# A change to a kernel

A Trainium2 kernel in Tile for eight cores. Each change is traced through the code before it is run; then its result is given, and at the end why.

## The inputs

From the reference program:

~~~python
D_MODEL = 1024
BATCH = 1
SEQ = 2048
DEPTH = 1
CHUNK = 64
SB_BLOCK = 128
EPS = 1e-6
DN_HEADS = 4
DN_DK = 128
DN_DV = 128
DN_CONV = 4
SB_HEADS = 8
SB_DH = 64
DN_WIDTH = DN_HEADS * DN_DV
SB_WIDTH = SB_HEADS * SB_DH
N_BRANCH = 2
A_QKV1 = 2 * DN_HEADS * DN_DK + DN_WIDTH
A_Z1 = A_QKV1 + DN_WIDTH
A_B1 = A_Z1 + DN_HEADS
A_A1 = A_B1 + DN_HEADS
B_QKV1 = A_A1 + 3 * SB_WIDTH
B_Z1 = B_QKV1 + SB_WIDTH
G1 = B_Z1 + N_BRANCH * D_MODEL
PROJ_WIDTH = G1
kernel_name = 'hybrid_deltanet_stickbreaking_gated_merge'
_drawn_inputs = setup_float32
def setup_float32(seed: int = 0) -> dict:
    key = jax.random.key(0)
    ks = jax.random.split(key, 14)
    f32 = jnp.float32
    nl = DEPTH
    nrm = jax.random.normal
    x = nrm(ks[0], (BATCH, SEQ, D_MODEL), f32)
    norm_gain = 1.0 + 0.02 * nrm(ks[1], (nl, D_MODEL), f32)
    w_in = nrm(ks[2], (nl, D_MODEL, PROJ_WIDTH), f32) * D_MODEL ** -0.5
    b_gate = 0.02 * nrm(ks[3], (nl, N_BRANCH * D_MODEL), f32)
    conv_w = nrm(ks[4], (nl, DN_CONV, A_QKV1), f32) * DN_CONV ** -0.5
    a_log = jnp.log(jax.random.uniform(ks[5], (nl, DN_HEADS), f32, minval=1.0, maxval=16.0))
    dt = jnp.exp(jax.random.uniform(ks[6], (nl, DN_HEADS), f32,
                                    minval=math.log(1e-3), maxval=math.log(1e-1)))
    dt_bias = dt + jnp.log(-jnp.expm1(-dt))
    dn_out_gain = 1.0 + 0.02 * nrm(ks[7], (nl, DN_DV), f32)
    sb_q_gain = 1.0 + 0.02 * nrm(ks[8], (nl, SB_DH), f32)
    sb_k_gain = 1.0 + 0.02 * nrm(ks[9], (nl, SB_DH), f32)
    w_up_a = nrm(ks[10], (nl, DN_WIDTH, D_MODEL), f32) * DN_WIDTH ** -0.5
    w_up_b = nrm(ks[11], (nl, SB_WIDTH, D_MODEL), f32) * SB_WIDTH ** -0.5
    w_out = nrm(ks[12], (nl, D_MODEL, D_MODEL), f32) * D_MODEL ** -0.5
    return {'x': x, 'norm_gain': norm_gain, 'w_in': w_in, 'b_gate': b_gate, 'conv_w': conv_w,
            'a_log': a_log, 'dt_bias': dt_bias, 'dn_out_gain': dn_out_gain,
            'sb_q_gain': sb_q_gain, 'sb_k_gain': sb_k_gain, 'w_up_a': w_up_a,
            'w_up_b': w_up_b, 'w_out': w_out}
def setup_float32(seed=0):
    import zlib
    import numpy as np
    out = dict(_drawn_inputs(seed))
    spreads = {}
    factors = {'norm_gain': 4.413,
     'b_gate': 8.0,
     'a_log': 2.764,
     'dn_out_gain': 8.0,
     'sb_q_gain': 8.0,
     'sb_k_gain': 8.0}
    for name, (base, spread) in spreads.items():
        noise = np.random.default_rng([zlib.crc32(name.encode()), seed]).standard_normal(out[name].shape)
        drawn = base * np.exp(spread * noise) if base else spread * noise
        out[name] = __import__('jax').numpy.asarray(drawn.astype(out[name].dtype))
    for name, factor in factors.items():
        out[name] = (out[name] * factor).astype(out[name].dtype)
    return out
def setup_inputs():
    return {k: jnp.asarray(v).astype(jnp.bfloat16) for k, v in setup_float32(0).items()}
~~~

## The kernel

This version passes the check below. Parts that the changes do not touch are left out, as marked.

~~~python
import numpy as np
import ml_dtypes
import concourse.bass as bass
from concourse import mybir
from concourse.libnrt import (
    TRN2_NUM_CORES_PER_NODE as NODE,
    PhysicalAddress,
    get_dma_mask_from_physical,
    logical_to_physical_core_id,
)
BF = mybir.dt.bfloat16
F32 = mybir.dt.float32
A = mybir.ActivationFunctionType
OP = mybir.AluOpType
AX = mybir.AxisListType
GROUPS = [list(range(8))]
S, D = 2048, 1024
NT = 8
CB = 2056
CG = 4104
def input_shard_spec():
    return {"x": (None, ("core_a", "core_b", "hbm"), None)}
# ... lines 23 to 47 left out
def kernel(tc, ins, outs):
    nc = tc.nc
    PSUM = bass.MemoryType.PSUM
# ... lines 51 to 60 left out
    with contextlib.ExitStack() as es:
        P = es.enter_context(tc.tile_pool(name="big", bufs=1))
        W = es.enter_context(tc.tile_pool(name="work", bufs=2))
        PG = es.enter_context(tc.tile_pool(name="pg", bufs=3, space=PSUM))
        PB = es.enter_context(tc.tile_pool(name="pb", bufs=2, space=PSUM))
        PA = es.enter_context(tc.tile_pool(name="pa", bufs=2, space=PSUM))
        PT = es.enter_context(tc.tile_pool(name="pt", bufs=1, space=PSUM))
        early = contextlib.ExitStack()
        E = early.enter_context(tc.tile_pool(name="early", bufs=1))
        late = []
        EARLY = {"u", "wgT", "wgR", "wsT", "wsR", "dg", "prm", "tbb", "sqn", "actqk", "kbt", "dec", "qn"}
        LATE = {"rb", "oas", "wfin"}
        def t1(shape, dt, name):
            pool = E if name in EARLY else late[0] if name in LATE else P
            return pool.tile(shape, dt, name=name)
        def g3():
            return PG.tile([128, 4, 128], F32, name="g3", tag="pg")
# ... lines 78 to 82 left out
        C = {k: cbt[:, o:o + n] for k, (o, n) in off.items()}
        ident = C["ident"]
        W2 = w_in[0]
        def wcols(start, n):
            return W2[:, bass.ds(start, n)].rearrange("(k p) c -> p k c", p=128)
# ... lines 88 to 92 left out
        alb = t1([128, 2], BF, "alb")
        dng = t1([128, 128], BF, "dng")
        wgT = t1([128, 8, 384], BF, "wgT")
        wgR = t1([128, 8, 136], BF, "wgR")
# ... lines 97 to 121 left out
        xn = E.tile([128, 2, D], BF, name="xn", tag="e4")
# ... lines 123 to 125 left out
        ppn = PA.tile([128, 8], BF, name="ppn", tag="pa")
# ... lines 127 to 129 left out
        for t in range(2):
# ... lines 131 to 134 left out
            pt = PG.tile([128, 8, 128], BF, name="ptr", tag="pg")
# ... lines 136 to 138 left out
        xa = [P.tile([128, 8, 8, 128], BF, name="xa%d" % t, tag="xa%d" % t) for t in range(2)]
# ... lines 140 to 143 left out
        ppf = PA.tile([128, 128], BF, name="ppf", tag="pa")
        nc.tensor.transpose(ppf[:], prm[:], ident)
        nc.vector.tensor_copy(pf[:, 8:37], ppf[:, 8:37])
        def held(dst, src):
            one = dst
            while len(one.shape) > 2:
                one = one[:, 0]
            nc.gpsimd.tensor_copy(one[0:1, 0:1], xa[0][0:1, 0, 0, 0:1])
            nc.sync.dma_start(dst, src)
# ... lines 153 to 161 left out
        wgc = [P.tile([128, 8, 512], BF, name="wg%d" % c, tag="wg%d" % c) for c in range(4)]
# ... lines 163 to 170 left out
        for p in range(2):
            for b in range(3):
# ... lines 173 to 176 left out
                if p:
                    ph = PA.tile([128, 4], F32, name="ph", tag="pa")
# ... lines 179 to 184 left out
        cva = E.tile([128, 1024], F32, name="cva", tag="e4")
# ... lines 186 to 201 left out
        def norm(b, n):
            dst, on = ((qn, "o128"), (kn, "ones"))[b]
            sl = slice(512 * n, 512 * n + 512)
            pn = g3()
            nc.tensor.matmul(pn[:].rearrange("p a f -> p (a f)"), C[on], sqn[:, b, sl], start=True, stop=True)
            rr = W.tile([128, 512], F32, name="rr")
            nc.scalar.activation(rr[:], pn[:].rearrange("p a f -> p (a f)"), A.Ln, bias=epx[:, b:b + 1])
            nc.scalar.activation(rr[:], rr[:], A.Exp, scale=-0.5)
            (nc.vector if b else nc.gpsimd).tensor_tensor(dst[:, sl], actqk[:, b, sl], rr[:], OP.mult)
# ... lines 211 to 213 left out
        def vunit(t):
            j = t % 4
            if j == 0:
                pvs[t // 4] = PB.tile([128, 4, 128], F32, name="pv", tag="pb")
            pv = pvs[t // 4]
            for k in range(8):
                nc.tensor.matmul(pv[:, j, :], xa[t % 2][:, t // 2, k, :], wsR[:, k, :], start=(k == 0), stop=(k == 7))
            if j == 3:
                nc.vector.tensor_copy(vz[:, t - 3:t + 1, :], pv[:])
        qk = P.tile([128, S], BF, name="qk", tag="qk")
        kT = P.tile([64, S], BF, name="kT", tag="kT")
# ... lines 225 to 231 left out
        def qkproj(h, p, half):
            if half == 0:
                pqs[h, p] = PB.tile([128, 4, 128], F32, name="pq", tag="pb")
            pq = pqs[h, p]
            for k in range(4 * half, 4 * half + 4):
                nc.tensor.matmul(pq[:], wsT[:, k, :], xa[p][:, 4 * h:4 * h + 4, k, :], start=(k == 0), stop=(k == 7))
        def qkcopy(h, p):
            qr = qrs[h, p] = W.tile([128, 4, 128], F32, name="qr", bufs=4)
            nc.vector.tensor_copy(qr[:], pqs[h, p][:])
        def qksq(h, p):
            sq = qrs[h, p, "sq"] = W.tile([128, 4, 128], BF, name="sqb")
            nc.scalar.activation(sq[:], qrs[h, p][:], A.Square)
        def qkpn(h, p):
            pn = PA.tile([128, 4, 128], F32, name="pn", tag="pa")
            nc.tensor.matmul(pn[:], C["bd"], qrs[h, p, "sq"][:], start=True, stop=True)
            rr = qrs[h, p, "rr"] = W.tile([128, 4, 128], F32, name="rr")
            nc.scalar.activation(rr[:], pn[:], A.Ln, bias=epx[:, 1:2])
            nc.scalar.activation(rr[:], rr[:], A.Exp, scale=-0.5)
        def qkfin(h, p):
            dst = qkv[:, 4 * h:4 * h + 4, p, :]
            nc.vector.scalar_tensor_tensor(dst, qrs[h, p][:], qks[:, 0:1], qrs[h, p, "rr"][:], OP.mult, OP.mult)
            nc.sync.dma_start(ktv[:, 4 * h:4 * h + 4, p, :], dst[64:128])
        vp = t1([128, 16, 64], BF, "vp")
        def shifted(ps, h, stop):
            v8 = vz[:, 8 * h:8 * h + 8, 0:64]
            nc.tensor.matmul(ps[:], C["sh"], v8, start=True, stop=False)
            lo = 1 if h == 0 else 0
            nc.tensor.matmul(ps[:, lo:8, :], C["sh0"], vz[:, 8 * h + lo - 1:8 * h + 7, 0:64], start=False, stop=stop)
        def diffs(h):
            pd = PB.tile([128, 8, 64], F32, name="pd", tag="pb")
            shifted(pd, h, True)
            nc.vector.tensor_tensor(vp[:, 8 * h:8 * h + 8, :], pd[:], vz[:, 8 * h:8 * h + 8, 0:64], OP.subtract)
        zg = t1([128, NT, 128], BF, "zg")
        ba = t1([128, NT, 2], F32, "ba")
        for t0, n in ((0, 3), (3, 3), (6, 2)):
            pz = PB.tile([128, 3, 136], F32, name="pz", tag="pb")
# ... lines 268 to 272 left out
            nc.vector.tensor_copy(ba[:, t0:t0 + n, 1:2], pz[:, 0:n, bass.ds(132 + hd, 1)])
            nc.scalar.copy(zg[:, t0:t0 + n, :], pz[:, 0:n, 0:128])
            if t0 == 0:
                norm(1, 1)
        man2 = contextlib.ExitStack()
        man2.enter_context(tc.manual_schedule(engines={mybir.EngineType.PE, mybir.EngineType.DVE}))
        albf = t1([128, 2], F32, "albf")
        nc.vector.tensor_copy(albf[:], alb[:])
        negA = t1([128, 1], F32, "negA")
        nc.scalar.activation(negA[:], albf[:, 0:1], A.Exp)
        nc.vector.tensor_scalar_mul(negA[:], negA[:], -1.0)
        gg = t1([128, NT], F32, "gg")
        gx = t1([128, 2, NT], F32, "gx")
        beta = t1([128, NT], F32, "beta")
        nc.vector.tensor_scalar(gx[:, 0, :], ba[:, :, 1], albf[:, 1:2], None, OP.add)
        nc.vector.tensor_scalar_mul(gx[:, 1, :], gx[:, 0, :], -1.0)
        nc.vector.tensor_tensor(gx[:, 1, :], gx[:, 0, :], gx[:, 1, :], OP.min)
        nc.scalar.activation(gx[:, 1, :], gx[:, 1, :], A.Exp)
        nc.scalar.activation(gx[:, 1, :], gx[:, 1, :], A.Ln, bias=1.0)
        nc.vector.scalar_tensor_tensor(gg[:], gx[:, 0, :], 0.0, gx[:, 1, :], OP.max, OP.add)
        nc.vector.tensor_scalar_mul(gg[:], gg[:], negA[:, 0:1])
        nc.scalar.activation(beta[:], ba[:, :, 0], A.Exp, scale=-1.0)
        nc.vector.tensor_scalar(beta[:], beta[:], 1.0, None, OP.add)
        nc.vector.reciprocal(beta[:], beta[:])
        norm(0, 0)
        norm(0, 1)
        qkproj(0, 0, 0)
        qkproj(0, 0, 1)
        pgc = PA.tile([128, 3, NT], F32, name="pgc", tag="pa")
        nc.tensor.matmul(pgc[:, 0, :], triF, gg[:], start=True, stop=True)
        nc.tensor.matmul(pgc[:, 1, :], onesF, gg[:], start=True, stop=True)
        nc.tensor.matmul(pgc[:, 2, :], latF, gg[:], start=True, stop=True)
        tgf = E.tile([128, NT, 128], F32, name="tgf", tag="e4")
        tbb = t1([128, NT, 128], BF, "tbb")
        ngc = t1([128, NT], F32, "ngc")
        egs = t1([128, 3, NT], F32, "egs")
        bge = t1([128, NT], F32, "bge")
        b4 = [128, 4, 128]
        for n in range(2):
            tl = slice(4 * n, 4 * n + 4)
            nc.gpsimd.tensor_tensor(tbb[:, tl, :], ident.unsqueeze(1).to_broadcast(b4), beta[:, tl].unsqueeze(2).to_broadcast(b4), OP.mult)
            nc.vector.tensor_tensor(tgf[:, tl, :], triF.unsqueeze(1).to_broadcast(b4), gg[:, tl].unsqueeze(2).to_broadcast(b4), OP.mult)
            if n == 0:
                nc.vector.tensor_scalar_mul(ngc[:], pgc[:, 0, :], -1.0)
                nc.scalar.activation(egs[:], pgc[:], A.Exp)
        nc.vector.tensor_tensor(bge[:], beta[:], egs[:, 0, :], OP.mult)
        qkcopy(0, 0)
        egl = []
        dec = t1([128, NT, 128], BF, "dec")
        qd = t1([128, 1024], BF, "qd")
        kbt = t1([128, 1024], BF, "kbt")
        pgs = {}
        def dec_g(n):
            pg = pgs["g", n] = g3()
            nc.tensor.matmul(pg[:], onesF, tgf[:, 4 * n:4 * n + 4, :], start=True, stop=True)
            eg = W.tile([128, 512], BF, name="eg")
            nc.scalar.activation(eg[:], pg[:].rearrange("p a b -> p (a b)"), A.Exp)
            egl.append(eg)
            dm = W.tile([128, 4, 128], F32, name="dm", bufs=1)
            for j in range(4):
                t = 4 * n + j
                nc.vector.scalar_tensor_tensor(dm[:, j, :], pg[:, j, :], ngc[:, t:t + 1], C["neg"], OP.add, OP.add)
            nc.scalar.activation(dec[:, 4 * n:4 * n + 4, :], dm[:], A.Exp)
        def dec_b(n):
            sl = slice(512 * n, 512 * n + 512)
            pb = g3()
            nc.tensor.matmul(pb[:], C["ones"], tbb[:, 4 * n:4 * n + 4, :], start=True, stop=True)
            nc.vector.tensor_tensor(kbt[:, sl], kn[:, sl], pb[:].rearrange("p a b -> p (a b)"), OP.mult)
        MT = t1([128, NT, 128], BF, "MT")
        QK = t1([128, NT, 128], BF, "QK")
        Xc = P.tile([128, NT, 128], BF, name="Xc", tag="Xc")
        Yc = t1([128, NT, 128], BF, "Yc")
        def bc(m):
            return m.unsqueeze(1).to_broadcast([128, 4, 128])
        cls = {}
        def mask(n, l):
            cl = cls[n, l] = W.tile(b4, BF, name="cl%d" % n, bufs=3)
            (nc.vector if l < 3 else nc.gpsimd).tensor_tensor(cl[:], MT[:, 4 * n:4 * n + 4, :], bc(C["m%d" % l]), OP.mult)
        def mstart(n):
            tl = slice(4 * n, 4 * n + 4)
            pk = g3()
            for j in range(4):
                sl = slice(128 * (4 * n + j), 128 * (4 * n + j) + 128)
                nc.tensor.matmul(pk[:, j, :], kn[:, sl], kbt[:, sl], start=True, stop=True)
            nc.vector.tensor_tensor(MT[:, tl, :], pk[:], dec[:, tl, :], OP.mult)
            mask(n, 0)
            nc.vector.tensor_tensor(Yc[:, tl, :], bc(ident), cls[n, 0][:], OP.subtract)
        def mflip(n):
            tl = slice(4 * n, 4 * n + 4)
            px = PA.tile([128, 4, 128], BF, name="px", tag="pa")
            for j in range(4):
                nc.tensor.transpose(px[:, j, :], Yc[:, 4 * n + j, :], ident)
            nc.scalar.copy(Xc[:, tl, :], px[:])
            mask(n, 1)
        def qpart(n):
            tl = slice(4 * n, 4 * n + 4)
            pq = g3()
            for j in range(4):
                sl = slice(128 * (4 * n + j), 128 * (4 * n + j) + 128)
                nc.tensor.matmul(pq[:, j, :], kn[:, sl], qn[:, sl], start=True, stop=True)
            nc.vector.tensor_tensor(QK[:, tl, :], pq[:], dec[:, tl, :], OP.mult)
            sl = slice(512 * n, 512 * n + 512)
            nc.gpsimd.tensor_tensor(qd[:, sl], qn[:, sl], egl[n][:], OP.mult)
        def level(l, fill):
            fill = list(fill) + [()] * 4
            ITs = {}
            def run(k):
                for f in fill[k]:
                    f()
            for n in range(2):
                if l < 6:
                    mask(n, l + 1)
                pT = g3()
                for j in range(4):
                    nc.tensor.matmul(pT[:, j, :], cls[n, l][:, j, :], Xc[:, 4 * n + j, :], start=True, stop=True)
                IT = ITs[n] = W.tile(b4, BF, name="IT%d" % n)
                nc.vector.tensor_tensor(IT[:], bc(ident), pT[:], OP.subtract)
                run(n)
            for n in range(2):
                tl = slice(4 * n, 4 * n + 4)
                if l < 6:
                    pX = g3()
                    for j in range(4):
                        nc.tensor.matmul(pX[:, j, :], Yc[:, 4 * n + j, :], ITs[n][:, j, :], start=True, stop=True)
                    if n == 0:
                        nc.vector.tensor_copy(Xc[:, tl, :], pX[:])
                    else:
                        nc.scalar.copy(Xc[:, tl, :], pX[:])
                pY = g3()
                for j in range(4):
                    nc.tensor.matmul(pY[:, j, :], ITs[n][:, j, :], Yc[:, 4 * n + j, :], start=True, stop=True)
                nc.scalar.copy(Yc[:, tl, :], pY[:])
                run(2 + n)
        def rows(n):
            tl = slice(4 * n, 4 * n + 4)
            pt = PA.tile([128, 4, 256], BF, name="ptk", tag="pa")
            for j in range(4):
                t = 4 * n + j
                sl = slice(128 * t, 128 * t + 128)
                nc.tensor.transpose(pt[:, j, 0:128], kn[:, sl], ident)
                nc.tensor.transpose(pt[:, j, 128:256], actv[:, sl], ident)
            nc.vector.tensor_tensor(kg[:, tl, 0:128], pt[:, :, 0:128], bge[:, tl].unsqueeze(2).to_broadcast(b4), OP.mult)
            nc.vector.tensor_tensor(kg[:, tl, 128:256], pt[:, :, 128:256], beta[:, tl].unsqueeze(2).to_broadcast(b4), OP.mult)
            nc.vector.tensor_tensor(kd[:, tl, :], pt[:, :, 0:128], egs[:, 2, tl].unsqueeze(2).to_broadcast(b4), OP.mult)
        def solve_u(n):
            for t in (4 * n, 4 * n + 2):
                pw = PG.tile([128, 2, 256], F32, name="pw", tag="pg")
                for j in range(2):
                    nc.tensor.matmul(pw[:, j, :], Yc[:, t + j, :], kg[:, t + j, :], start=True, stop=True)
                nc.scalar.copy(wu[:, t:t + 2, :], pw[:])
        def solve_s(n):
            tl = slice(4 * n, 4 * n + 4)
            p2 = g3()
            for j in range(4):
                nc.tensor.matmul(p2[:, j, :], kd[:, 4 * n + j, :], wu[:, 4 * n + j, 128:256], start=True, stop=True)
            nc.scalar.copy(Bm[:, tl, :], p2[:])
            p1 = g3()
            for j in range(4):
                nc.tensor.matmul(p1[:, j, :], wu[:, 4 * n + j, 0:128], kd[:, 4 * n + j, :], start=True, stop=True)
            for j in range(4):
                t = 4 * n + j
                nc.vector.scalar_tensor_tensor(AT[:, t, :], ident, egs[:, 1, t:t + 1], p1[:, j, :], OP.mult, OP.subtract)
        def wtr(n):
            tl = slice(4 * n, 4 * n + 4)
            p3 = g3()
            for j in range(4):
                nc.tensor.matmul(p3[:, j, :], kg[:, 4 * n + j, 0:128], Yc[:, 4 * n + j, :], start=True, stop=True)
            nc.scalar.copy(wT[:, tl, :], p3[:])
        def chain(St, first, ts):
            for t in ts:
                if first and t == 0:
                    nc.vector.tensor_copy(St[:, 1, :], Bm[:, 0, :])
                    continue
                if not first and t == NT - 1:
                    break
                pS = PA.tile([128, 128], F32, name="pS", tag="pa")
                nc.tensor.matmul(pS[:], AT[:, t, :], St[:, t, :], start=True, stop=True)
                nc.vector.tensor_tensor(St[:, t + 1, :], pS[:], Bm[:, t, :], OP.add)
        oacc = t1([128, 16, 64], F32, "oacc")
        def sb_z(k0):
            pz = PB.tile([128, 2, 256], F32, name="psz", tag="pb")
# ... lines 454 to 459 left out
            else:
                nc.scalar.activation(sp[:, 14, :], pz[:, 0, :], A.Softplus)
                nc.scalar.activation(sp[:, 15, 0:128], pz[:, 1, 0:128], A.Softplus)
            k2 = C["kltq"].unsqueeze(1).to_broadcast([128, 2, 128])
            nc.gpsimd.tensor_tensor(sp[:, k0:k0 + 2, 0:128], sp[:, k0:k0 + 2, 0:128], k2, OP.mult)
        def sb_f(k0):
            pe = PB.tile([128, 2, 256], F32, name="pe", tag="pb")
            if k0 < 14:
                nc.tensor.matmul(pe[:], C["suf"], sp[:, k0:k0 + 2, :], start=True, stop=False)
                nc.tensor.matmul(pe[:, :, 128:256], C["ones"], sp[:, k0 + 1:k0 + 3, 0:128], start=False, stop=True)
                nc.scalar.activation(Fm[:, k0:k0 + 2, :], pe[:], A.Exp, scale=-1.0)
            else:
                nc.tensor.matmul(pe[:, 0, :], C["suf"], sp[:, 14, :], start=True, stop=False)
                nc.tensor.matmul(pe[:, 0, 128:256], C["ones"], sp[:, 15, 0:128], start=False, stop=True)
                nc.tensor.matmul(pe[:, 1, 0:128], C["suf"], sp[:, 15, 0:128], start=True, stop=True)
                nc.scalar.activation(Fm[:, 14, :], pe[:, 0, :], A.Exp, scale=-1.0)
                nc.scalar.activation(Fm[:, 15, 0:128], pe[:, 1, 0:128], A.Exp, scale=-1.0)
            k2 = C["kltq"].unsqueeze(1).to_broadcast([128, 2, 128])
            nc.vector.tensor_tensor(Fm[:, k0:k0 + 2, 0:128], Fm[:, k0:k0 + 2, 0:128], k2, OP.mult)
        def sb_av(h):
            po = PB.tile([128, 8, 64], F32, name="po", tag="pb")
            shifted(po, h, False)
            for j in range(8):
                b = 8 * h + j
                if b:
                    nc.tensor.matmul(po[:, j, :], Fm[:, b - 1, 128:256], vp[:, b - 1, :], start=False, stop=False)
                nc.tensor.matmul(po[:, j, :], Fm[:, b, 0:128], vp[:, b, :], start=False, stop=(j == 7))
            nc.vector.tensor_copy(oacc[:, 8 * h:8 * h + 8, :], po[:])
        gt = t1([128, 16, 256], BF, "gt")
        hbg = t1([128, 17], F32, "hbg")
        pgt = PT.tile([128, 2, 256], F32, name="pgt")
        def ghalf(m, t):
            pg = pgt[:, m % 2, :]
            for k in range(8):
                nc.tensor.matmul(pg[:, 128 * t:128 * t + 128], wgc[m // 4][:, k, 128 * (m % 4):128 * (m % 4) + 128], xT[t][:, k, :], start=(k == 0), stop=(k == 7))
            if t:
                nc.scalar.activation(gt[:, m, :], pg, A.Tanh, bias=hbg[:, m:m + 1], scale=0.5)
        def gate(m):
            ghalf(m, 0)
            ghalf(m, 1)
        def fn(f, *a):
            return lambda: f(*a)
        def vu(a, b):
            return [fn(vunit, t) for t in range(a, b)]
        dec_g(0)
        dec_b(0)
        qksq(0, 0)
        qkproj(0, 1, 0)
        dec_g(1)
        mstart(0)
        qkproj(0, 1, 1)
        dec_b(1)
        qkcopy(0, 1)
        mflip(0)
        qkpn(0, 0)
        qkproj(1, 0, 0)
        mstart(1)
        qkproj(1, 0, 1)
        mflip(1)
        qkfin(0, 0)
        qkcopy(1, 0)
        level(1, [[fn(qksq, 0, 1), fn(qkproj, 1, 1, 0)], [fn(qkpn, 0, 1), fn(qkproj, 1, 1, 1), fn(qkfin, 0, 1)], vu(0, 1), [fn(qkcopy, 1, 1)] + vu(1, 2)])
        level(2, [[fn(qksq, 1, 0)] + vu(2, 4), [fn(qkpn, 1, 0)] + vu(4, 5), [fn(qkfin, 1, 0)] + vu(5, 6), vu(6, 7)])
        level(3, [[fn(qksq, 1, 1)] + vu(7, 8), [fn(qkpn, 1, 1)] + vu(8, 10), [fn(qkfin, 1, 1)] + vu(10, 11), vu(11, 12)])
        level(4, [[fn(qpart, 0)] + vu(12, 13), vu(13, 14), [fn(qpart, 1)] + vu(14, 15), vu(15, 16)])
        early.close()
        late.append(es.enter_context(tc.tile_pool(name="late", bufs=1, reuse_waits="tile")))
        wfin = t1([128, 16, D], BF, "wfin")
        wua, wub, wo = wfin[:, 0:4, :], wfin[:, 4:8, :], wfin[:, 8:16, :]
        for w, nm in ((wub, "w_up_b"), (wua, "w_up_a"), (wo, "w_out")):
            nc.sync.dma_start(w, ins[nm][0].rearrange("(k p) c -> p k c", p=128))
        x1 = P.tile([128, 8, 1024], BF, name="x1", tag="xa1")
        kg = x1[:, 0:2, :].rearrange("p a (t f) -> p (a t) f", f=256)
        wu = x1[:, 2:4, :].rearrange("p a (t f) -> p (a t) f", f=256)
        kd, wT, AT, Bm = (x1[:, i, :].rearrange("p (t f) -> p t f", f=128) for i in range(4, 8))
        spF = P.tile([128, 2, 16, 256], BF, name="spF", tag="xa0")
        sp, Fm = spF[:, 0], spF[:, 1]
        def z(*ks):
            return [fn(sb_z, k) for k in ks]
        def f(*ks):
            return [fn(sb_f, k) for k in ks]
        def go(fs):
            for g in fs:
                g()
        level(5, [[fn(rows, 0)], [fn(diffs, 0)], [fn(rows, 1)], [fn(diffs, 1)] + z(0, 2)])
        level(6, [z(4), z(6), z(8), z(10)])
        solve_u(0)
        go(z(12))
        solve_u(1)
        go(z(14))
        solve_s(0)
        nc.vector.tensor_copy(hbg[0:1, :], sp[0:1, 15, 0:17])
        nc.vector.tensor_scalar_mul(hbg[:, 0:16], bgf, 0.5)
        nc.vector.memset(hbg[:, 16:17], 0.0)
        S1 = t1([128, NT + 1, 128], BF, "S1")
        solve_s(1)
        chain(S1, True, [0, 1])
        go(f(0))
        for t, k0 in ((2, 2), (3, 4), (4, 6), (5, 8), (6, 10), (7, 12)):
            chain(S1, True, [t])
            if t < 7:
                go(f(k0))
        Sg = t1([128, 8, 128], BF, "Sg")
        with tc.collective(replica_groups=GROUPS, shared_outs=[Sg[:]], sems=1) as cc:
            (recv,) = cc.sems
            inc = cc.remote_dma_broadcast_einops(Sg[:], S1[:, NT, :], remote_sem=recv, repeat="R p f -> S p R f")
            cc.wait_inc(recv, inc, acquire=[Sg[:]])
        go(f(12, 14))
        wtr(0)
        sb_av(0)
        wtr(1)
        sb_av(1)
        fm = t1([1, 1], F32, "fm")
        fi = t1([1, 1], mybir.dt.int32, "fi")
        nc.vector.tensor_reduce(fm[:], Fm[0:1, 1:15, 128:256], AX.XY, OP.max)
        nc.vector.tensor_scalar(fi[:], fm[:], 0.0, None, OP.is_gt)
        zh = P.tile([128, 2, 16, 64], BF, name="zh", tag="Yz")
        zt, zu = zh[:, 0], zh[:, 1]
        nc.scalar.activation(zu, vz[:, :, 64:128], A.Tanh, scale=0.5, bias=hbg[:, 16:17])
        nc.vector.scalar_tensor_tensor(zt, zu, 1.0, vz[:, :, 64:128], OP.add, OP.mult)
        th = zh[:, 1].rearrange("p (t a) f -> p t (a f)", a=2)
        nc.scalar.activation(th, zg[:], A.Tanh, scale=0.5, bias=hbg[:, 16:17])
        nc.vector.scalar_tensor_tensor(zg[:], th, 1.0, zg[:], OP.add, OP.mult)
        nc.gpsimd.tensor_tensor(zg[:], zg[:], dng[:].unsqueeze(1).to_broadcast([128, NT, 128]), OP.mult)
        for m in range(8, 8 + 5):
            gate(m)
        man2.close()
        man.close()
        ET = mybir.EngineType
        flag = nc.values_load(fi[0:1, 0:1], engines=[ET.PE, ET.Activation, ET.DVE], min_val=0, max_val=1)
        sFx = P.tile([128, 2, 16, 128], BF, name="sFx", tag="wg2")
        spx, Fx = sFx[:, 0], sFx[:, 1]
        with tc.If(flag > 0):
            for b in range(2, 16):
                for k0 in range(0, b - 1, 4):
                    n = min(4, b - 1 - k0)
                    pz = PB.tile([128, 4, 128], F32, name="pfz", tag="pb")
                    for j in range(n):
                        nc.tensor.matmul(pz[:, j, :], kT[:, 128 * (k0 + j):128 * (k0 + j) + 128], qk[0:64, 128 * b:128 * b + 128], start=True, stop=True)
                    nc.scalar.activation(spx[:, k0:k0 + n, :], pz[:, 0:n, :], A.Softplus)
                for k0 in range(0, b - 1, 4):
                    n = min(4, b - 1 - k0)
                    pe = PB.tile([128, 4, 128], F32, name="pfe", tag="pb")
                    nc.tensor.matmul(pe[:, 0:n, :], C["suf"], spx[:, k0:k0 + n, :], start=True, stop=True)
                    nc.scalar.activation(Fx[:, k0:k0 + n, :], pe[:, 0:n, :], A.Exp, scale=-1.0)
                pcar = PA.tile([128, 16], F32, name="pcar", tag="pa")
                for kb in range(b + 1):
                    st = spx[:, kb, :] if kb < b - 1 else sp[:, b - 1, 128:256] if kb == b - 1 else sp[:, b, 0:128]
                    nc.tensor.matmul(pcar[:], st, C["step"][:, 16 - kb:32 - kb], start=(kb == 0), stop=(kb == b))
                ce = W.tile([128, 16], F32, name="ce")
                nc.scalar.activation(ce[:], pcar[:], A.Exp, scale=-1.0)
                for k0 in range(0, b - 1, 8):
                    n = min(8, b - 1 - k0)
                    po = PB.tile([128, 8, 64], F32, name="pfo", tag="pb")
                    for j in range(n):
                        nc.tensor.matmul(po[:, j, :], Fx[:, k0 + j, :], vp[:, k0 + j, :], start=True, stop=True)
                    ow = W.tile([128, 8, 64], F32, name="ow", bufs=1)
                    nc.vector.tensor_tensor(ow[:, 0:n, :], po[:, 0:n, :], ce[:, k0:k0 + n].unsqueeze(2).to_broadcast([128, n, 64]), OP.mult)
                    orow = W.tile([128, 64], F32, name="orow", bufs=1)
                    nc.vector.tensor_reduce(orow[:], ow[:, 0:n, :].rearrange("p k d -> p d k"), AX.X, OP.add)
                    nc.vector.tensor_tensor(oacc[:, b, :], oacc[:, b, :], orow[:], OP.add)
        man = contextlib.ExitStack()
        man.enter_context(tc.manual_schedule(engines={ET.PE, ET.DVE, ET.Activation}))
        fill = [(m, t) for m in list(range(8 + 5, 16)) + list(range(8)) for t in range(2)]
        def filler(n=1):
            for _ in range(n):
                if fill:
                    ghalf(*fill.pop(0))
        S2 = P.tile([128, NT, 128], BF, name="S2", tag="Xc")
        oas = t1([128, 16, 128], BF, "oas")
        ss = t1([128, NT], F32, "sso")
        ro = t1([128, NT], F32, "ro")
        ob = P.tile([128, 16, 64], BF, name="ob", tag="kT")[:]
        rb = t1([128, 8, 2, 64], BF, "rb")
        ra = P.tile([128, 8, 2, 128], BF, name="ra", tag="qk")
        vns, pos = {}, {}
        def opv(n):
            tl = slice(4 * n, 4 * n + 4)
            pv = g3()
            for j in range(4):
                nc.tensor.matmul(pv[:, j, :], wT[:, 4 * n + j, :], S2[:, 4 * n + j, :], start=True, stop=True)
            vn = vns[n] = W.tile([128, 4, 128], BF, name="vn")
            nc.vector.tensor_tensor(vn[:], wu[:, tl, 128:256], pv[:], OP.subtract)
        def opo(n):
            po = pos[n] = g3()
            for j in range(4):
                t = 4 * n + j
                nc.tensor.matmul(po[:, j, :], qd[:, 128 * t:128 * t + 128], S2[:, t, :], start=True, stop=False)
                nc.tensor.matmul(po[:, j, :], QK[:, t, :], vns[n][:, j, :], start=False, stop=True)
            for j in range(4):
                jk = W.tile([128, 128], BF, name="jk")
                nc.scalar.activation(jk[:], po[:, j, :], A.Square, accum_out=ss[:, 4 * n + j:4 * n + j + 1])
        def oend(n):
            po = pos[n]
            tl = slice(4 * n, 4 * n + 4)
            nc.vector.tensor_scalar(ss[:, tl], ss[:, tl], 4.0 / 128, 4e-6, OP.mult, OP.add)
            nc.gpsimd.tensor_tensor(ro[:, tl], ss[:, tl], mh[:], OP.pow)
            for j in range(4):
                t = 4 * n + j
                nc.vector.scalar_tensor_tensor(oas[:, t, :], po[:, j, :], ro[:, t:t + 1], zg[:, t, :], OP.mult, OP.mult)
            if n == 0:
                nc.gpsimd.tensor_copy(oas[:, 8:12, :], oas[:, tl, :])
            else:
                nc.scalar.copy(oas[:, 12:16, :], oas[:, tl, :])
        def step(t):
            chain(S2, False, [t])
        nc.vector.tensor_scalar_mul(S2[:, 0, :], Sg[:, bass.ds(2 * hd, 1), :].rearrange("p o f -> p (o f)"), sf[:, 0:1])
        step(0)
        filler()
        step(1)
        nc.vector.scalar_tensor_tensor(ob, oacc[:], 0.5, zt, OP.mult, OP.mult)
        with tc.collective(replica_groups=GROUPS, shared_outs=[rb[:]], sems=1) as cc:
            i1 = cc.remote_dma_broadcast_einops(rb[:], ob, remote_sem=cc.sems[0], rearrange="R p (S t) f -> S p R t f", sizes={"S": 8, "t": 2})
            cc.wait_inc(cc.sems[0], i1, acquire=[rb[:]])
        filler()
        step(2)
        filler()
        opv(0)
        step(3)
        filler()
        step(4)
# ... lines 681 to 692 left out
        with tc.collective(replica_groups=GROUPS, shared_outs=[ra[:]], sems=1) as cc:
            i0 = cc.remote_dma_broadcast_einops(ra[:], oas[:], remote_sem=cc.sems[0], rearrange="R p (S t) f -> S p R t f", sizes={"S": 8, "t": 2})
            cc.wait_inc(cc.sems[0], i0, acquire=[ra[:]])
        filler(len(fill))
        ro4 = P.tile([128, 4, 2, 4, 128], BF, name="ro4", tag="wg2")
        rbS = ro4[:, 0].rearrange("p t c (h f) -> p t (c h) f", h=2)
        nc.vector.tensor_copy(rbS, rb[:].rearrange("p h t f -> p t h f"))
        obT, raS, oaT = ro4[:, 1], ro4[:, 2], ro4[:, 3]
        mbuf = P.tile([128, 2, 8, 128], F32, name="mbuf", tag="wg3")
        gtv = gt[:].rearrange("p m (t f) -> p t m f", t=2)
        for t in range(2):
            pt2 = PA.tile([128, 4, 128], BF, name="pto2", tag="pa")
# ... lines 705 to 707 left out
        for t in range(2):
            for m0 in (0, 4):
                pb = PB.tile([128, 4, 128], F32, name="pyb", tag="pb")
# ... lines 711 to 717 left out
        mg = P.tile([128, 2, 8, 128], BF, name="mg", tag="wg0")
        yo = [P.tile([128, 512], BF, name="yo%d" % i, tag="yo%d" % i) for i in range(4)]
        ya = [P.tile([128, 8, D], BF, name="ya%d" % t, tag="xa%d" % t) for t in range(2)]
        def rot(t):
            nc.vector.tensor_copy(raS[:, t], ra5[:, :, bass.ds(rs, 1), t, :].rearrange("p h o f -> p h (o f)"))
            pt = PA.tile([128, 4, 128], BF, name="pto", tag="pa")
            for c in range(4):
                nc.tensor.transpose(pt[:, c, :], raS[:, t, c, :], ident)
            nc.vector.tensor_copy(oaT[:, t], pt[:])
        def upa(t, m0):
            pa = PB.tile([128, 4, 128], F32, name="pya", tag="pb")
            for j in range(4):
                m = m0 + j
                for c in range(4):
                    nc.tensor.matmul(pa[:, j, :], wua[:, c, 128 * m:128 * m + 128], oaT[:, t, c, :], start=(c == 0), stop=(c == 3))
            ma = W.tile([128, 4, 128], F32, name="qr", bufs=4)
            nc.vector.scalar_tensor_tensor(ma[:], gtv[:, t, m0:m0 + 4, :], 1.0, pa[:], OP.add, OP.mult)
            nc.vector.tensor_tensor(mg[:, t, m0:m0 + 4, :], ma[:], mbuf[:, t, m0:m0 + 4, :], OP.add)
        def outproj(t, e):
            py = PG.tile([128, 512], F32, name="py", tag="pg")
            for m in range(8):
                nc.tensor.matmul(py[:], mg[:, t, m, :], wo[:, m, 512 * e:512 * e + 512], start=(m == 0), stop=(m == 7))
            nc.vector.scalar_tensor_tensor(yo[2 * t + e][:], py[:], 0.5, xs[:, t, 512 * e:512 * e + 512], OP.mult, OP.add)
# ... lines 741 to 777 left out
~~~

## The check

Each version is built for the chip and then run in the instruction-level simulator with its race detector on. The run must end, and the outputs must be finite and agree with the reference within bounds. A version can fail by a data race, a semaphore race, a deadlock, NaN or inf, wrong values, a read of memory that it has not written, or a refusal by the build. The simulator fills memory that was never written with NaN and refuses most reads of bytes that still belong to an earlier tile. Tile gives a tile its slot at its first write; tiles of one tag take their slots in the order in which the code first writes them, while other ready work may be reordered; a deadlock over slots is found when the kernel is built.

## Change 1, to the kernel above

~~~diff
--- before.py
+++ after.py
@@ -69,7 +69,7 @@
         E = early.enter_context(tc.tile_pool(name="early", bufs=1))
         late = []
         EARLY = {"u", "wgT", "wgR", "wsT", "wsR", "dg", "prm", "tbb", "sqn", "actqk", "kbt", "dec", "qn"}
-        LATE = {"rb", "oas", "wfin"}
+        LATE = {"rb", "oas", "wfin", "zh"}
         def t1(shape, dt, name):
             pool = E if name in EARLY else late[0] if name in LATE else P
             return pool.tile(shape, dt, name=name)
@@ -298,6 +298,7 @@
         norm(0, 1)
         qkproj(0, 0, 0)
         qkproj(0, 0, 1)
+        qkproj(0, 1, 0)
         pgc = PA.tile([128, 3, NT], F32, name="pgc", tag="pa")
         nc.tensor.matmul(pgc[:, 0, :], triF, gg[:], start=True, stop=True)
         nc.tensor.matmul(pgc[:, 1, :], onesF, gg[:], start=True, stop=True)
@@ -316,7 +317,6 @@
                 nc.vector.tensor_scalar_mul(ngc[:], pgc[:, 0, :], -1.0)
                 nc.scalar.activation(egs[:], pgc[:], A.Exp)
         nc.vector.tensor_tensor(bge[:], beta[:], egs[:, 0, :], OP.mult)
-        qkcopy(0, 0)
         egl = []
         dec = t1([128, NT, 128], BF, "dec")
         qd = t1([128, 1024], BF, "qd")
@@ -328,6 +328,8 @@
             eg = W.tile([128, 512], BF, name="eg")
             nc.scalar.activation(eg[:], pg[:].rearrange("p a b -> p (a b)"), A.Exp)
             egl.append(eg)
+        def dec_e(n):
+            pg = pgs["g", n]
             dm = W.tile([128, 4, 128], F32, name="dm", bufs=1)
             for j in range(4):
                 t = 4 * n + j
@@ -373,47 +375,56 @@
             nc.vector.tensor_tensor(QK[:, tl, :], pq[:], dec[:, tl, :], OP.mult)
             sl = slice(512 * n, 512 * n + 512)
             nc.gpsimd.tensor_tensor(qd[:, sl], qn[:, sl], egl[n][:], OP.mult)
+        ITs = {}
+        def lvT(n, l):
+            if l < 6:
+                mask(n, l + 1)
+            pT = g3()
+            for j in range(4):
+                nc.tensor.matmul(pT[:, j, :], cls[n, l][:, j, :], Xc[:, 4 * n + j, :], start=True, stop=True)
+            IT = ITs[n, l] = W.tile(b4, BF, name="IT%d" % n)
+            nc.vector.tensor_tensor(IT[:], bc(ident), pT[:], OP.subtract)
+        def lvX(n, l):
+            tl = slice(4 * n, 4 * n + 4)
+            IT = ITs[n, l]
+            if l < 6:
+                pX = g3()
+                for j in range(4):
+                    nc.tensor.matmul(pX[:, j, :], Yc[:, 4 * n + j, :], IT[:, j, :], start=True, stop=True)
+                if n == 0:
+                    nc.vector.tensor_copy(Xc[:, tl, :], pX[:])
+                else:
+                    nc.scalar.copy(Xc[:, tl, :], pX[:])
+            pY = g3()
+            for j in range(4):
+                nc.tensor.matmul(pY[:, j, :], IT[:, j, :], Yc[:, 4 * n + j, :], start=True, stop=True)
+            nc.scalar.copy(Yc[:, tl, :], pY[:])
         def level(l, fill):
-            fill = list(fill) + [()] * 4
-            ITs = {}
+            fill = list(fill) + [[]] * 4
             def run(k):
-                for f in fill[k]:
-                    f()
-            for n in range(2):
-                if l < 6:
-                    mask(n, l + 1)
-                pT = g3()
-                for j in range(4):
-                    nc.tensor.matmul(pT[:, j, :], cls[n, l][:, j, :], Xc[:, 4 * n + j, :], start=True, stop=True)
-                IT = ITs[n] = W.tile(b4, BF, name="IT%d" % n)
-                nc.vector.tensor_tensor(IT[:], bc(ident), pT[:], OP.subtract)
-                run(n)
-            for n in range(2):
-                tl = slice(4 * n, 4 * n + 4)
-                if l < 6:
-                    pX = g3()
-                    for j in range(4):
-                        nc.tensor.matmul(pX[:, j, :], Yc[:, 4 * n + j, :], ITs[n][:, j, :], start=True, stop=True)
-                    if n == 0:
-                        nc.vector.tensor_copy(Xc[:, tl, :], pX[:])
-                    else:
-                        nc.scalar.copy(Xc[:, tl, :], pX[:])
-                pY = g3()
-                for j in range(4):
-                    nc.tensor.matmul(pY[:, j, :], ITs[n][:, j, :], Yc[:, 4 * n + j, :], start=True, stop=True)
-                nc.scalar.copy(Yc[:, tl, :], pY[:])
-                run(2 + n)
-        def rows(n):
-            tl = slice(4 * n, 4 * n + 4)
-            pt = PA.tile([128, 4, 256], BF, name="ptk", tag="pa")
+                for g in fill[k]:
+                    g()
+            lvT(0, l)
+            run(0)
+            if l > 1:
+                lvX(1, l - 1)
+            run(1)
+            lvX(0, l)
+            run(2)
+            lvT(1, l)
+            run(3)
+        pts = {}
+        def rowsT(n):
+            pt = pts[n] = PA.tile([128, 4, 256], BF, name="ptk", tag="pa")
             for j in range(4):
                 t = 4 * n + j
                 sl = slice(128 * t, 128 * t + 128)
                 nc.tensor.transpose(pt[:, j, 0:128], kn[:, sl], ident)
                 nc.tensor.transpose(pt[:, j, 128:256], actv[:, sl], ident)
-            nc.vector.tensor_tensor(kg[:, tl, 0:128], pt[:, :, 0:128], bge[:, tl].unsqueeze(2).to_broadcast(b4), OP.mult)
-            nc.vector.tensor_tensor(kg[:, tl, 128:256], pt[:, :, 128:256], beta[:, tl].unsqueeze(2).to_broadcast(b4), OP.mult)
-            nc.vector.tensor_tensor(kd[:, tl, :], pt[:, :, 0:128], egs[:, 2, tl].unsqueeze(2).to_broadcast(b4), OP.mult)
+        def rows(n, k):
+            tl = slice(4 * n, 4 * n + 4)
+            dst, src, sc = ((kg[:, tl, 0:128], pts[n][:, :, 0:128], bge[:, tl]), (kg[:, tl, 128:256], pts[n][:, :, 128:256], beta[:, tl]), (kd[:, tl, :], pts[n][:, :, 0:128], egs[:, 2, tl]))[k]
+            nc.vector.tensor_tensor(dst, src, sc.unsqueeze(2).to_broadcast(b4), OP.mult)
         def solve_u(n):
             for t in (4 * n, 4 * n + 2):
                 pw = PG.tile([128, 2, 256], F32, name="pw", tag="pg")
@@ -485,7 +496,6 @@
                     nc.tensor.matmul(po[:, j, :], Fm[:, b - 1, 128:256], vp[:, b - 1, :], start=False, stop=False)
                 nc.tensor.matmul(po[:, j, :], Fm[:, b, 0:128], vp[:, b, :], start=False, stop=(j == 7))
             nc.vector.tensor_copy(oacc[:, 8 * h:8 * h + 8, :], po[:])
-        gt = t1([128, 16, 256], BF, "gt")
         hbg = t1([128, 17], F32, "hbg")
         pgt = PT.tile([128, 2, 256], F32, name="pgt")
         def ghalf(m, t):
@@ -502,26 +512,29 @@
         def vu(a, b):
             return [fn(vunit, t) for t in range(a, b)]
         dec_g(0)
+        dec_e(0)
         dec_b(0)
-        qksq(0, 0)
-        qkproj(0, 1, 0)
+        qkproj(0, 1, 1)
         dec_g(1)
         mstart(0)
-        qkproj(0, 1, 1)
+        qkcopy(0, 0)
+        qksq(0, 0)
+        qkproj(1, 0, 0)
+        dec_e(1)
         dec_b(1)
-        qkcopy(0, 1)
         mflip(0)
         qkpn(0, 0)
-        qkproj(1, 0, 0)
+        qkproj(1, 0, 1)
+        qkcopy(0, 1)
         mstart(1)
-        qkproj(1, 0, 1)
+        qkfin(0, 0)
+        qkproj(1, 1, 0)
         mflip(1)
-        qkfin(0, 0)
         qkcopy(1, 0)
-        level(1, [[fn(qksq, 0, 1), fn(qkproj, 1, 1, 0)], [fn(qkpn, 0, 1), fn(qkproj, 1, 1, 1), fn(qkfin, 0, 1)], vu(0, 1), [fn(qkcopy, 1, 1)] + vu(1, 2)])
-        level(2, [[fn(qksq, 1, 0)] + vu(2, 4), [fn(qkpn, 1, 0)] + vu(4, 5), [fn(qkfin, 1, 0)] + vu(5, 6), vu(6, 7)])
-        level(3, [[fn(qksq, 1, 1)] + vu(7, 8), [fn(qkpn, 1, 1)] + vu(8, 10), [fn(qkfin, 1, 1)] + vu(10, 11), vu(11, 12)])
-        level(4, [[fn(qpart, 0)] + vu(12, 13), vu(13, 14), [fn(qpart, 1)] + vu(14, 15), vu(15, 16)])
+        level(1, [[fn(qkproj, 1, 1, 1), fn(qksq, 0, 1)], vu(0, 1), [fn(qkpn, 0, 1)] + vu(1, 2), [fn(qkcopy, 1, 1), fn(qkfin, 0, 1)] + vu(2, 3)])
+        level(2, [[fn(qksq, 1, 0)] + vu(3, 4), vu(4, 5), [fn(qkpn, 1, 0)] + vu(5, 6), [fn(qkfin, 1, 0)] + vu(6, 7)])
+        level(3, [[fn(qksq, 1, 1)] + vu(7, 8), vu(8, 9), [fn(qkpn, 1, 1)] + vu(9, 10), [fn(qkfin, 1, 1)] + vu(10, 11)])
+        level(4, [[fn(qpart, 0)] + vu(11, 12), vu(12, 13), [fn(qpart, 1)] + vu(13, 14), vu(14, 16)])
         early.close()
         late.append(es.enter_context(tc.tile_pool(name="late", bufs=1, reuse_waits="tile")))
         wfin = t1([128, 16, D], BF, "wfin")
@@ -541,53 +554,69 @@
         def go(fs):
             for g in fs:
                 g()
-        level(5, [[fn(rows, 0)], [fn(diffs, 0)], [fn(rows, 1)], [fn(diffs, 1)] + z(0, 2)])
-        level(6, [z(4), z(6), z(8), z(10)])
+        level(5, [[fn(rowsT, 0), fn(rows, 0, 0)], [fn(rows, 0, 1)], [fn(rowsT, 1), fn(rows, 0, 2)] + z(0), [fn(rows, 1, 0)] + z(2)])
+        lvT(0, 6)
+        go(z(4))
+        lvX(1, 5)
+        go(z(6))
+        rows(1, 1)
+        lvX(0, 6)
+        go(z(8))
+        lvT(1, 6)
+        rows(1, 2)
         solve_u(0)
+        go(z(10))
+        lvX(1, 6)
         go(z(12))
+        S1 = t1([128, NT + 1, 128], BF, "S1")
+        solve_s(0)
         solve_u(1)
         go(z(14))
-        solve_s(0)
+        diffs(0)
+        chain(S1, True, [0, 1])
+        diffs(1)
+        chain(S1, True, [2])
+        solve_s(1)
+        go(f(0))
+        chain(S1, True, [3])
         nc.vector.tensor_copy(hbg[0:1, :], sp[0:1, 15, 0:17])
         nc.vector.tensor_scalar_mul(hbg[:, 0:16], bgf, 0.5)
         nc.vector.memset(hbg[:, 16:17], 0.0)
-        S1 = t1([128, NT + 1, 128], BF, "S1")
-        solve_s(1)
-        chain(S1, True, [0, 1])
-        go(f(0))
-        for t, k0 in ((2, 2), (3, 4), (4, 6), (5, 8), (6, 10), (7, 12)):
-            chain(S1, True, [t])
-            if t < 7:
-                go(f(k0))
+        go(f(2))
+        chain(S1, True, [4])
+        go(f(4))
+        chain(S1, True, [5])
+        go(f(6))
+        chain(S1, True, [6])
+        go(f(8))
+        chain(S1, True, [7])
         Sg = t1([128, 8, 128], BF, "Sg")
         with tc.collective(replica_groups=GROUPS, shared_outs=[Sg[:]], sems=1) as cc:
             (recv,) = cc.sems
             inc = cc.remote_dma_broadcast_einops(Sg[:], S1[:, NT, :], remote_sem=recv, repeat="R p f -> S p R f")
             cc.wait_inc(recv, inc, acquire=[Sg[:]])
-        go(f(12, 14))
+        fm = t1([1, 2], F32, "fm")
+        fi = t1([1, 1], mybir.dt.int32, "fi")
+        go(f(10))
+        nc.vector.tensor_reduce(fm[:, 0:1], Fm[0:1, 1:10, 128:256], AX.XY, OP.max)
         wtr(0)
+        go(f(12))
         sb_av(0)
+        go(f(14))
+        nc.vector.tensor_reduce(fm[:, 1:2], Fm[0:1, 10:15, 128:256], AX.XY, OP.max)
+        nc.vector.tensor_tensor(fm[:, 0:1], fm[:, 0:1], fm[:, 1:2], OP.max)
+        nc.vector.tensor_scalar(fi[:], fm[:, 0:1], 0.0, None, OP.is_gt)
         wtr(1)
         sb_av(1)
-        fm = t1([1, 1], F32, "fm")
-        fi = t1([1, 1], mybir.dt.int32, "fi")
-        nc.vector.tensor_reduce(fm[:], Fm[0:1, 1:15, 128:256], AX.XY, OP.max)
-        nc.vector.tensor_scalar(fi[:], fm[:], 0.0, None, OP.is_gt)
-        zh = P.tile([128, 2, 16, 64], BF, name="zh", tag="Yz")
+        zh = t1([128, 3, 16, 64], BF, "zh")
         zt, zu = zh[:, 0], zh[:, 1]
         nc.scalar.activation(zu, vz[:, :, 64:128], A.Tanh, scale=0.5, bias=hbg[:, 16:17])
         nc.vector.scalar_tensor_tensor(zt, zu, 1.0, vz[:, :, 64:128], OP.add, OP.mult)
-        th = zh[:, 1].rearrange("p (t a) f -> p t (a f)", a=2)
-        nc.scalar.activation(th, zg[:], A.Tanh, scale=0.5, bias=hbg[:, 16:17])
-        nc.vector.scalar_tensor_tensor(zg[:], th, 1.0, zg[:], OP.add, OP.mult)
-        nc.gpsimd.tensor_tensor(zg[:], zg[:], dng[:].unsqueeze(1).to_broadcast([128, NT, 128]), OP.mult)
-        for m in range(8, 8 + 5):
-            gate(m)
         man2.close()
         man.close()
         ET = mybir.EngineType
         flag = nc.values_load(fi[0:1, 0:1], engines=[ET.PE, ET.Activation, ET.DVE], min_val=0, max_val=1)
-        sFx = P.tile([128, 2, 16, 128], BF, name="sFx", tag="wg2")
+        sFx = P.tile([128, 2, 16, 128], BF, name="sFx", tag="gt")
         spx, Fx = sFx[:, 0], sFx[:, 1]
         with tc.If(flag > 0):
             for b in range(2, 16):
@@ -620,7 +649,8 @@
                     nc.vector.tensor_tensor(oacc[:, b, :], oacc[:, b, :], orow[:], OP.add)
         man = contextlib.ExitStack()
         man.enter_context(tc.manual_schedule(engines={ET.PE, ET.DVE, ET.Activation}))
-        fill = [(m, t) for m in list(range(8 + 5, 16)) + list(range(8)) for t in range(2)]
+        gt = P.tile([128, 16, 256], BF, name="gt", tag="gt")
+        fill = [(m, t) for m in list(range(8, 16)) + list(range(8)) for t in range(2)]
         def filler(n=1):
             for _ in range(n):
                 if fill:
@@ -666,6 +696,8 @@
         nc.vector.tensor_scalar_mul(S2[:, 0, :], Sg[:, bass.ds(2 * hd, 1), :].rearrange("p o f -> p (o f)"), sf[:, 0:1])
         step(0)
         filler()
+        th = zh[:, 2].rearrange("p (t a) f -> p t (a f)", a=2)
+        nc.scalar.activation(th, zg[:], A.Tanh, scale=0.5, bias=hbg[:, 16:17])
         step(1)
         nc.vector.scalar_tensor_tensor(ob, oacc[:], 0.5, zt, OP.mult, OP.mult)
         with tc.collective(replica_groups=GROUPS, shared_outs=[rb[:]], sems=1) as cc:
@@ -674,6 +706,8 @@
         filler()
         step(2)
         filler()
+        nc.vector.scalar_tensor_tensor(zg[:], th, 1.0, zg[:], OP.add, OP.mult)
+        nc.gpsimd.tensor_tensor(zg[:], zg[:], dng[:].unsqueeze(1).to_broadcast([128, NT, 128]), OP.mult)
         opv(0)
         step(3)
         filler()
~~~

### Trace

1. Hunks in order.
- `LATE` gains `"zh"`, so that tile goes to pool `late`.
- `qkproj(0, 1, 0)` moves up in front of `pgc` (tag `pb`); `qkcopy(0, 0)` moves down.
- `dec_g` is split into `dec_g` and `dec_e` (tag `pg`, tile `dm`).
- `level` becomes `lvT`/`lvX`, with half 1 lagging (`ITs`, `cls`, `Xc`, `Yc`, tag `pg`).
- `rows` is split into `rowsT` and `rows(n, k)` (tag `pa`).
- `gt` leaves `t1`; `sFx` goes from tag `wg2` to tag `gt`, and `gt` is created under that tag after the If.
- The calls of levels 1 to 4 are redistributed over `qk*` and `vu`.
- Levels 5 and 6, the solves, `diffs`, `chain` and `f` are reordered; `fm` becomes `[1, 2]`.
- `zh` grows to three planes, the early gates go, `fill` starts at 8, and the `th` and `zg` work moves past the If.

2. Can tag `pb` (two slots) block? A cycle here needs a tile's last access to be written at or after the first write of the tile that needs its slot. After the three `pz` tiles, the first writes run pq00, pq01, pq10, pq11, pv0, pv1 and so on.
- `qkproj(1, 0, 0)` needs pq00 gone; `qkcopy(0, 0)` stands two lines above it.
- `qkproj(1, 1, 0)` needs pq01 gone; `qkcopy(0, 1)` stands before `mstart(1)`, above it.
- pv0 is first written in level 1 `run(1)` and needs pq10 gone; `qkcopy(1, 0)` precedes level 1.
- pv1 starts at `vunit(4)` in level 2 `run(1)`. `qkcopy(1, 1)` ran in level 1 `run(3)`, and pv0 was copied at `vunit(3)` in level 2 `run(0)`.

At most two are live at any point, so the order is acyclic.

3. Are the vunits complete? The spans are 0, 1, 2 in level 1; 3, 4, 5, 6 in level 2; 7, 8, 9, 10 in level 3; 11, 12, 13, and 14 with 15 in level 4. Every t from 0 to 15 appears once, in order, so `nc.vector.tensor_copy(vz[:, t - 3:t + 1, :], pv[:])` runs four times. All reads of `wsR` and `xa` come before `early.close()` and before `x1` and `spF` take tags `xa1` and `xa0`.

4. Does the split of `dec_g` strand a `pg` slot? The three slots are taken as g0, b0, g1, then pk0, then b1. pk0 can use g0's slot, because `eg` and `dec_e(0)` come earlier. b1 comes after `dec_e(1)`, and b0 was read by `dec_b(0)`. g1 stays live across only pk0. `dm` has `bufs=1`; the ACT Exp of `dec_e(0)` releases it before `dec_e(1)`. `mstart(0)` reads `kbt` from `dec_b(0)` and `dec` from `dec_e(0)`, and `mstart(1)` follows `dec_b(1)` and `dec_e(1)`.

5. Does the q/k chain keep its producers?
- `qksq(0, 0)` follows `qkcopy(0, 0)`; `qkpn(0, 0)` and then `qkfin(0, 0)` follow.
- For (0,1): copy before level 1, square in `run(0)`, pn in `run(2)`, fin in `run(3)`.
- For (1,0): copy before level 1, the rest in level 2 runs 0, 2, 3.
- For (1,1): copy in level 1, the rest in level 3.

Four `qr` tiles fill `bufs=4`. All of `qkfin` precedes `z(0)`, so `qk` and the `ktv` DMAs have writers first.

6. Do the skewed levels use stale `Xc` or `Yc`? Level 1 runs lvT(0,1), lvX(0,1), lvT(1,1). Level 3 runs lvT(0,3), lvX(1,2), lvX(0,3), lvT(1,3). At lvT(1,3), half 1 of `Xc` is level 2's result, which is right. Level 5 ends with lvT(1,5). The tail is lvT(0,6), lvX(1,5), lvX(0,6), lvT(1,6), lvX(1,6), so each half completes levels 1 to 6.

`ITs[n, l]` is written by lvT before its lvX. `cls[n, 6]` comes from lvT(n,5), and `mask(n, 1)` from `mflip`. With three `cl` slots, at most l and l+1 are live. Each `pg` tile of `lvT` and `lvX` is evacuated in the function that makes it. lvX(1,4) falls after `early.close()`, but uses only `IT`, `Xc` and `Yc`, which lie in `W` and `P`.

7. Does `ptk` hold `pa` too long? `rowsT(0)` and `rowsT(1)` take both slots. `rows(0, 2)` releases the first and `rows(1, 2)` the second. No other `pa` tile is written between them; the next is `pS` in `chain`, after `rows(1, 2)`. Each tile is 4·256·2 = 2048 bytes, one bank. Each multiply has one PSUM tensor input, as the Trainium skill's PSUM page requires of VectorE, and writes SBUF.

8. Do the solves read finished data?
- `solve_u(0)` follows lvX(0,6), `rows(0, 0)` and `rows(0, 1)`.
- `solve_s(0)` needs `kd` from `rows(0, 2)`, in level 5.
- `solve_u(1)` follows lvX(1,6) and all of `rows(1, k)`.
- `chain` for t = 0 to 3 uses only `AT` and `Bm` of half 0; t = 4 comes after `solve_s(1)`; t = 7 writes `S1[:, 8, :]` before the broadcast.

Both `diffs` precede `sb_av`. `hbg` copies `sp[0:1, 15, 0:17]` after `z(14)`; part of `sb_z` is left out, but its block-15 columns 0:128 write is visible.

9. Does the flag reduce an unwritten `Fm`? `Fm[0:1, 1:10, ...]` covers blocks 1 to 9; f(0) to f(8) write 0 to 9. `Fm[0:1, 10:15, ...]` covers 10 to 14, after f(14), which writes the full row of 14 and only 0:128 of 15. Block 15's right half is outside the range. `sb_av(0)` reads blocks 0 to 7. Both elements of `fm` are written before the max, so the union equals the old 1:15.

10. Can `sFx` and `gt` share? Each is 8192 bytes (2·16·128·2 and 16·256·2). `gt` is first written by the Tanh in `ghalf(8, 1)`, past the If that holds every access to `sFx`, and nothing reads `sFx` later. Is any write of `gt` now before the If? The loop `for m in range(8, 8 + 5)` is removed, so none is. `wg2` now keeps `wgc[2]` until its gates run, and `ro4` takes the slot after `filler(len(fill))`. `fill` holds 16·2 = 32 halves, covering all m with both t, so `gtv` is fully written.

11. Is `th` right? `zh[:, 2]` is `[128, 16, 64]`, rearranged to `[128, 8, 128]`, matching `zg`. The Tanh after `step(0)` reads the original `zg`; the scale and the `dng` multiply come before `opv(0)`. Is `zg` consumed earlier? Its reader is `oend`, which needs `pos[n]` from `opo`, which needs `vns` from `opv`; so no. `zt` is plane 0 and untouched by `th`. `hbg[:, 16:17]` is set well before.

12. Space: `zh` is 3·16·64·2 = 6144 bytes in `late`, with `wfin` 32768, `oas` 4096 and `rb` 2048, 45056 in all. The 4096-byte use of tag `Yz` goes away. The totals of `E` and `P` depend on lines left out (several tiles are declared there), so no limit can be formed; the growth is small at most. `late` opens with `reuse_waits="tile"`, which covers `zh` over old early bytes.

13. Nothing in steps 2 to 12 yields a failure. The riskiest new access is `gt` over `sFx`, closed by `gt`'s first write standing behind the whole If with the same size and tag. The next riskiest is lvT(1,l) after the lagging lvX(1,l-1), closed by the order in `level`. The space in unseen pools leaves some doubt. The forecast is that the version passes.

Verdict before the run: it passes the check (chance of passing: 80 in 100).

### Result

The version passed the check.

## Why change 1 passed

A near version deadlocked:

~~~text
concourse.bass_interp.DeadlockException: Deadlock detected!
Tile sFx_1352 (needed by I-1353, BassTileConditionalBlock from kernel.py::624) is waiting for a slot of tag 'wg2' of pool 'big' (bufs=1); all of that tag's slots are held by wg2_227.
If the tiles on a line above must be live at the same time, raise bufs= for their tag or give some of them another tag.
Core 0, ins I-2030, InstMatmult from kernel.py::460 deadlocked waiting for instruction I-1975, InstMatmult from kernel.py::640 to start in instruction I-2030
Core 0, ins I-2031, InstTensorTensor from kernel.py::461 deadlocked waiting for instruction I-2030, InstMatmult from kernel.py::460 to complete in instruction I-2031
[cut]
~~~

From that version to this one:

~~~diff
--- before.py
+++ after.py
@@ -497,5 +497,4 @@
                 nc.tensor.matmul(po[:, j, :], Fm[:, b, 0:128], vp[:, b, :], start=False, stop=(j == 7))
             nc.vector.tensor_copy(oacc[:, 8 * h:8 * h + 8, :], po[:])
-        gt = t1([128, 16, 256], BF, "gt")
         hbg = t1([128, 17], F32, "hbg")
         pgt = PT.tile([128, 2, 256], F32, name="pgt")
@@ -614,11 +613,9 @@
         nc.scalar.activation(zu, vz[:, :, 64:128], A.Tanh, scale=0.5, bias=hbg[:, 16:17])
         nc.vector.scalar_tensor_tensor(zt, zu, 1.0, vz[:, :, 64:128], OP.add, OP.mult)
-        for m in range(8, 8 + 1):
-            gate(m)
         man2.close()
         man.close()
         ET = mybir.EngineType
         flag = nc.values_load(fi[0:1, 0:1], engines=[ET.PE, ET.Activation, ET.DVE], min_val=0, max_val=1)
-        sFx = P.tile([128, 2, 16, 128], BF, name="sFx", tag="wg2")
+        sFx = P.tile([128, 2, 16, 128], BF, name="sFx", tag="gt")
         spx, Fx = sFx[:, 0], sFx[:, 1]
         with tc.If(flag > 0):
@@ -653,5 +650,6 @@
         man = contextlib.ExitStack()
         man.enter_context(tc.manual_schedule(engines={ET.PE, ET.DVE, ET.Activation}))
-        fill = [(m, t) for m in list(range(8 + 1, 16)) + list(range(8)) for t in range(2)]
+        gt = P.tile([128, 16, 256], BF, name="gt", tag="gt")
+        fill = [(m, t) for m in list(range(8, 16)) + list(range(8)) for t in range(2)]
         def filler(n=1):
             for _ in range(n):
~~~

The place most likely to break is the slot that `sFx` takes when the If block is reached. This version gives it tag `gt`: `sFx = P.tile([128, 2, 16, 128], BF, name="sFx", tag="gt")`. The only other tile of that tag, `gt`, is first written after the If by the Tanh of `ghalf(8, 1)`. The slot is therefore free at the If, and `gt` takes it once `sFx` is done. `wgc[2]` keeps `wg2` until its gates have run, and `ro4` comes after `filler(len(fill))`.

The near version shows what this prevents. `sFx` carried tag `wg2`, only `gate(8)` ran before the If, and `fill` began at `range(8 + 1, 16)`. Gates 9, 10 and 11 read `wgc[2]` after the If, so the If waited for a slot whose last readers stood behind it. The message names that pair: `sFx_1352`, needed by I-1353, waits for tag `wg2` with bufs=1, held by `wg2_227`. The waits on I-1975 and I-2030 are likely consequences. The kernel before the change was protected by `for m in range(8, 8 + 5)`, which ran gates 8 to 12 before the If.

The message fits this rule: with bufs=1, a tile waits for the slot until the last access to its holder is done.

The trace in hindsight. The forecast was right. Step 10 decided it: it put `sFx` and `gt` on one tag with every write of `gt` behind the If, and noted that "`wg2` now keeps `wgc[2]` until its gates run", which is the holder in the near version's message. Recounted: 16·2 = 32 halves, 8192 bytes for each of `sFx` and `gt`, and 45056 bytes in `late` all hold.



Step 12 rested on left-out lines for the totals of `E` and `P`, and step 8 partly on the left-out part of `sb_z`; the pass settles both for the build and the simulator. A chip run is not run.

To carry over. When work is moved from before a runtime If to after it, list the tiles that work reads, and check that no tile first written in the If needs the single slot of one of them.
